# Transformer block with windowed pooling, dilated attention and squared-ReLU MLP

A Trainium2 kernel in Tile, and a series of changes to it. Each change is traced through the code, then its result is given.

The kernel walks a list `order` of 176 weight tiles, two steps per tile. Each step `s` splits the weights of step `s + AHEAD` into F32R high and low parts on ScalarE and VectorE, at even `s` streams a later tile through the sync queue into one of four `raw` slots, and lets TensorE accumulate hi·hi, hi·lo and lo·hi products in PSUM. When an output group ends, its `end` function evacuates the accumulator, and `at` queues the follow-up work (scores, transposes, pooling, norms) for later steps. Large buffers share single-slot tags of pool `big` (`setA`, `setB`, `v0`, `v1`, `late0`, `late1`), so a tile waits until every accessor of the slot's previous holder is done. Semaphores come from tracked reads and writes, and `tc.manual_schedule()` keeps the instructions of each engine in the order the code writes them.

## The reference

~~~python
import jax, jax.numpy as jnp
from jax import lax
import numpy as np
D_MODEL = 2048
BATCH = 1
SEQ = 256
DEPTH = 1
MIX_WIDTH = D_MODEL
POOL_WIDTH = MIX_WIDTH // 2
POOL_WINDOWS = (2, 4, 8, 16)
POOL_GROUP = POOL_WIDTH // len(POOL_WINDOWS)
ATTN_WIDTH = MIX_WIDTH - POOL_WIDTH
HEAD_DIM = 128
N_HEADS = ATTN_WIDTH // HEAD_DIM
DILATED_PATTERNS = ((128, 1), (512, 4), (2048, 16))
MAX_WINDOW = max(w for w, _ in DILATED_PATTERNS)
Q_BLOCK = 128
IN_WIDTH = POOL_WIDTH + 3 * ATTN_WIDTH
D_FF = 4 * D_MODEL
NORM_EPS = 1e-6
kernel_name = "hybrid_pool_dilated_attn_block"
def rmsnorm(x, g):
    xf = x.astype(jnp.float32)
    y = xf * lax.rsqrt(jnp.mean(xf * xf, axis=-1, keepdims=True) + NORM_EPS)
    return (y * g.astype(jnp.float32)).astype(x.dtype)
def alibi_slopes():
    return 2.0 ** (-8.0 * jnp.arange(1, N_HEADS + 1, dtype=jnp.float32) / N_HEADS)
def pool_mixer(u, pool_w, pool_scale):
    B, S, _ = u.shape
    uf = u.astype(jnp.float32)
    cs = jnp.cumsum(uf, axis=1)
    pos = jnp.arange(1, S + 1, dtype=jnp.float32)[None, :, None]
    diffs = []
    for g, w in enumerate(POOL_WINDOWS):
        c = cs[..., g * POOL_GROUP:(g + 1) * POOL_GROUP]
        trailing = c - jnp.pad(c, ((0, 0), (w, 0), (0, 0)))[:, :S]
        mean = trailing / jnp.minimum(pos, float(w))
        diffs.append(mean - uf[..., g * POOL_GROUP:(g + 1) * POOL_GROUP])
    d = jnp.stack(diffs, axis=2).astype(u.dtype)
    y = jnp.einsum('bsgc,gcf->bsgf', d, pool_w).reshape(B, S, POOL_WIDTH)
    return y * pool_scale
def dilated_attention(q, k, v, slopes):
    B, S, H, Dh = q.shape
    scale = Dh ** -0.5
    kp = jnp.pad(k, ((0, 0), (MAX_WINDOW, 0), (0, 0), (0, 0)))
    vp = jnp.pad(v, ((0, 0), (MAX_WINDOW, 0), (0, 0), (0, 0)))
    qi = jnp.arange(Q_BLOCK)
    def block(b0):
        qb = lax.dynamic_slice_in_dim(q, b0, Q_BLOCK, axis=1).astype(jnp.float32) * scale
        kwin = lax.dynamic_slice_in_dim(kp, b0, Q_BLOCK + MAX_WINDOW, axis=1)
        vwin = lax.dynamic_slice_in_dim(vp, b0, Q_BLOCK + MAX_WINDOW, axis=1)
        ms, dens, nums = [], [], []
        for window, dil in DILATED_PATTERNS:
            dist = jnp.arange(window // dil + 1) * dil
            idx = qi[:, None] + MAX_WINDOW - dist[None, :]
            valid = (b0 + qi)[:, None] >= dist[None, :]
            kg = jnp.take(kwin, idx, axis=1).astype(jnp.float32)
            vg = jnp.take(vwin, idx, axis=1).astype(jnp.float32)
            s = jnp.einsum('bqhd,bqjhd->bqhj', qb, kg)
            s = s - slopes[:, None] * dist.astype(jnp.float32)[None, :]
            s = jnp.where(valid[None, :, None, :], s, -jnp.inf)
            m = jnp.max(s, axis=-1)
            p = jnp.exp(s - m[..., None])
            ms.append(m)
            dens.append(jnp.sum(p, axis=-1))
            nums.append(jnp.einsum('bqhj,bqjhd->bqhd', p, vg))
        m_all = jnp.stack(ms)
        w = jnp.exp(m_all - jnp.max(m_all, axis=0))
        den = jnp.sum(w * jnp.stack(dens), axis=0)
        num = jnp.sum(w[..., None] * jnp.stack(nums), axis=0)
        return num / den[..., None]
    starts = jnp.arange(S // Q_BLOCK) * Q_BLOCK
    out = lax.map(block, starts)
    return out.transpose(1, 0, 2, 3, 4).reshape(B, S, H * Dh).astype(q.dtype)
def setup_inputs(seed: int = 0) -> dict:
    key = jax.random.key(seed)
    ks = jax.random.split(key, 12)
    f32 = jnp.float32
    x = jax.random.normal(ks[0], (BATCH, SEQ, D_MODEL), f32)
    norm_mix_g = 1.0 + 0.05 * jax.random.normal(ks[1], (DEPTH, D_MODEL), f32)
    w_in = jax.random.normal(ks[2], (DEPTH, D_MODEL, IN_WIDTH), f32) * D_MODEL ** -0.5
    pool_w = jax.random.normal(ks[3], (DEPTH, len(POOL_WINDOWS), POOL_GROUP, POOL_GROUP), f32) * POOL_GROUP ** -0.5
    pool_scale = 1.0 + 0.1 * jax.random.normal(ks[4], (DEPTH, POOL_WIDTH), f32)
    pool_out_norm_g = 1.0 + 0.05 * jax.random.normal(ks[5], (DEPTH, POOL_WIDTH), f32)
    attn_out_norm_g = 1.0 + 0.05 * jax.random.normal(ks[6], (DEPTH, ATTN_WIDTH), f32)
    w_out = jax.random.normal(ks[7], (DEPTH, MIX_WIDTH, D_MODEL), f32) * MIX_WIDTH ** -0.5
    norm_mlp_g = 1.0 + 0.05 * jax.random.normal(ks[8], (DEPTH, D_MODEL), f32)
    w_up = jax.random.normal(ks[9], (DEPTH, D_MODEL, D_FF), f32) * D_MODEL ** -0.5
    w_down = jax.random.normal(ks[10], (DEPTH, D_FF, D_MODEL), f32) * D_FF ** -0.5
    norm_final_g = 1.0 + 0.05 * jax.random.normal(ks[11], (D_MODEL,), f32)
    return {"x": x, "norm_mix_g": norm_mix_g, "w_in": w_in, "pool_w": pool_w,
            "pool_scale": pool_scale, "pool_out_norm_g": pool_out_norm_g,
            "attn_out_norm_g": attn_out_norm_g, "w_out": w_out, "norm_mlp_g": norm_mlp_g,
            "w_up": w_up, "w_down": w_down, "norm_final_g": norm_final_g}
def reference(x, norm_mix_g, w_in, pool_w, pool_scale, pool_out_norm_g, attn_out_norm_g,
              w_out, norm_mlp_g, w_up, w_down, norm_final_g):
    B, S, _ = x.shape
    slopes = alibi_slopes()
    for l in range(DEPTH):
        h = rmsnorm(x, norm_mix_g[l])
        proj = h @ w_in[l]
        u = proj[..., :POOL_WIDTH]
        qkv = proj[..., POOL_WIDTH:].reshape(B, S, 3, N_HEADS, HEAD_DIM)
        y_pool = rmsnorm(pool_mixer(u, pool_w[l], pool_scale[l]), pool_out_norm_g[l])
        y_attn = rmsnorm(dilated_attention(qkv[:, :, 0], qkv[:, :, 1], qkv[:, :, 2], slopes),
                         attn_out_norm_g[l])
        x = x + jnp.concatenate([y_pool, y_attn], axis=-1) @ w_out[l]
        h = rmsnorm(x, norm_mlp_g[l])
        x = x + jnp.square(jax.nn.relu(h @ w_up[l])) @ w_down[l]
    return rmsnorm(x, norm_final_g)
_drawn_inputs = setup_inputs
def setup_inputs(seed=0):
    import zlib
    import numpy as np
    out = dict(_drawn_inputs(seed))
    spreads = {}
    factors = {}
    for name, (base, spread) in spreads.items():
        noise = np.random.default_rng([zlib.crc32(name.encode()), seed]).standard_normal(out[name].shape)
        drawn = base * np.exp(spread * noise) if base else spread * noise
        out[name] = __import__('jax').numpy.asarray(drawn.astype(out[name].dtype))
    for name, factor in factors.items():
        out[name] = (out[name] * factor).astype(out[name].dtype)
    return out
~~~

## The kernel

This version passes the check below.

~~~python
from contextlib import ExitStack
import concourse.bass as bass
import concourse.tile as tile
from concourse import mybir
from concourse._compat import with_exitstack
F32 = mybir.dt.float32
F32R = mybir.dt.float32r
AF = mybir.ActivationFunctionType
OP = mybir.AluOpType
AX = mybir.AxisListType
P = 128
S = 256
TT = S // P
D = 2048
KT = D // P
POOL = 1024
HD = 128
GROUPS = 4
GW = POOL // GROUPS
DFF = 8192
CA = 512
CB = 256
EPS = 1e-6
SCALE = HD ** -0.5
AHEAD = 4
RAW_AHEAD = 3
@with_exitstack
def hybrid_block(ctx: ExitStack, tc: tile.TileContext, xT, x, w_v, w_qkp, w_out, w_up, w_down,
                 pool_w, pool_scale, g_mix, g_cat, g_mlp, g_final, ident_in, negdist_in, lncount_in, out):
    nc = tc.nc
    ctx.enter_context(tc.manual_schedule())
    const = ctx.enter_context(tc.tile_pool(name="const", bufs=1))
    big = ctx.enter_context(tc.tile_pool(name="big", bufs=1))
    wraw = ctx.enter_context(tc.tile_pool(name="wraw", bufs=RAW_AHEAD + 1))
    wsplit = ctx.enter_context(tc.tile_pool(name="wsplit", bufs=AHEAD + 1))
    work = ctx.enter_context(tc.tile_pool(name="work", bufs=2))
    small = ctx.enter_context(tc.tile_pool(name="small", bufs=2))
    ps_acc = ctx.enter_context(tc.tile_pool(name="ps_acc", bufs=2, space=bass.MemoryType.PSUM))
    ps_tp = ctx.enter_context(tc.tile_pool(name="ps_tp", bufs=2, space=bass.MemoryType.PSUM))
    ps_at = ctx.enter_context(tc.tile_pool(name="ps_at", bufs=1, space=bass.MemoryType.PSUM))
    st = {}
    warm = const.tile([P, 1], F32, name="warm")
    nc.vector.memset(warm, 1.0)
    nc.scalar.activation(warm, warm, AF.Sqrt)
    gmix = const.tile([P, KT], F32, name="gmix")
    nc.scalar.dma_start(gmix, g_mix)
    h_op = big.tile([P, KT, 2, S], F32R, name="h_op", tag="setA")
    x_in = big.tile([P, 2, KT * S], F32, name="x_in", tag="setB")
    xt = x_in[:, 0].rearrange("p (k s) -> p k s", k=KT)
    xrows = x_in[:, 1].rearrange("p (t d) -> p t d", t=TT)
    def put(op, kt, src, gain):
        nc.scalar.activation(op[:, kt, 0], src, AF.Copy, scale=gain)
        nc.vector.scalar_tensor_tensor(op[:, kt, 1], src, gain, op[:, kt, 0].bitcast(F32),
                                       op0=OP.mult, op1=OP.subtract)
    def rsqrt_mean(ssq, n, name):
        m = small.tile([P, TT], F32, name=name + "_m", tag="rs_m")
        nc.vector.tensor_scalar(m, ssq, 1.0 / n, EPS, op0=OP.mult, op1=OP.add)
        s = small.tile([P, TT], F32, name=name + "_s", tag="rs_s")
        nc.scalar.activation(s, m, AF.Sqrt)
        r0 = small.tile([P, TT], F32, name=name + "_r0", tag="rs_r0")
        nc.vector.reciprocal(r0, s)
        t = small.tile([P, TT], F32, name=name + "_t", tag="rs_t")
        nc.vector.tensor_tensor(t, r0, r0, op=OP.mult)
        nc.vector.tensor_tensor(t, t, m, op=OP.mult)
        nc.vector.tensor_scalar(t, t, -0.5, 1.5, op0=OP.mult, op1=OP.add)
        r = const.tile([P, TT], F32, name=name)
        nc.vector.tensor_tensor(r, r0, t, op=OP.mult)
        return r
    order = []
    raws, splits, accs, tasks = {}, {}, {}, {}
    def load(t, pieces=1):
        if t >= len(order):
            return
        raws[t] = wraw.tile([P, 2048], F32, name="raw")
        n = 2048 // pieces
        for i in range(pieces):
            nc.sync.dma_start(raws[t][:, i * n:(i + 1) * n], order[t]["w"][:, i * n:(i + 1) * n])
    def split(s, pieces=1):
        t, half = divmod(s, 2)
        if t >= len(order):
            return
        src = raws[t][:, half * 1024:(half + 1) * 1024]
        hi = wsplit.tile([P, 1024], F32R, name="w_hi")
        lo = wsplit.tile([P, 1024], F32R, name="w_lo")
        splits[s] = (hi, lo)
        n = 1024 // pieces
        for i in range(pieces):
            c = slice(i * n, (i + 1) * n)
            nc.scalar.activation(hi[:, c], src[:, c], AF.Copy)
            nc.vector.tensor_tensor(lo[:, c], src[:, c], hi[:, c].bitcast(F32), op=OP.subtract)
    def products(s):
        t, half = divmod(s, 2)
        o = order[t]
        if half == 0 and o["first"]:
            accs[o["key"]] = ps_acc.tile([P, 2, 512], F32, name="acc")
        acc = accs[o["key"]]
        op = o["operand"]()
        hi, lo = splits.pop(s)
        kts = o["kts"]
        kts = kts[half * len(kts) // 2:(half + 1) * len(kts) // 2]
        for i, kt in enumerate(kts):
            first = o["first"] and half == 0 and i == 0
            last = o["last"] and half == 1 and i == len(kts) - 1
            if o["form"] == "A":
                c = slice(i * CA, (i + 1) * CA)
                for tt in range(TT):
                    q = slice(tt * P, (tt + 1) * P)
                    nc.tensor.matmul(acc[:, tt], op[:, kt, 0, q], hi[:, c], start=first, stop=False)
                    nc.tensor.matmul(acc[:, tt], op[:, kt, 0, q], lo[:, c], start=False, stop=False)
                    nc.tensor.matmul(acc[:, tt], op[:, kt, 1, q], hi[:, c], start=False, stop=last)
            else:
                for b in range(2):
                    c = slice(i * CB + b * P, i * CB + (b + 1) * P)
                    nc.tensor.matmul(acc[:, b], hi[:, c], op[:, kt].rearrange("p a s -> p (a s)"),
                                     start=first, stop=False)
                    nc.tensor.matmul(acc[:, b, S:], lo[:, c], op[:, kt, 0], start=False, stop=last)
    def add_a(w, key, kqs, operand, end):
        for n, kq in enumerate(kqs):
            order.append(dict(form="A", w=w(kq), kts=[kq * 4 + i for i in range(4)], key=key, first=n == 0,
                              last=n == len(kqs) - 1, operand=operand, end=end if n == len(kqs) - 1 else None))
    def add_b(w, key, operand, end):
        for n in range(2):
            order.append(dict(form="B", w=w(n), kts=[n * 8 + i for i in range(8)], key=key, first=n == 0,
                              last=n == 1, operand=operand, end=end if n == 1 else None))
    def at(step, f, *a):
        tasks.setdefault(step, []).append((f, a))
    def joined(key):
        acc = accs.pop(key)
        cross = work.tile([P, 2, S], F32, name="cross", tag="cross")
        nc.scalar.activation(cross, acc[:, :, S:], AF.Copy)
        z = work.tile([P, 2, S], F32, name="z", tag="z")
        nc.vector.tensor_tensor(z, acc[:, :, :S], cross, op=OP.add)
        return z
    def stat_x(tt):
        if tt == 0:
            st["ssx"] = const.tile([P, TT], F32, name="ssx")
        t = xrows[:, tt]
        nc.scalar.activation(t, t, AF.Square, accum_out=st["ssx"][:, tt:tt + 1])
    def norm_x():
        st["rx"] = rsqrt_mean(st["ssx"], D, "rx")
    def spread_rx():
        p = ps_tp.tile([P, S], F32, name="tp")
        for tt in range(TT):
            nc.tensor.transpose(p[:, tt * P:(tt + 1) * P], st["rx"][:, tt:tt + 1].to_broadcast([P, P]), ident)
        st["rrow"] = const.tile([P, S], F32, name="rrow")
        nc.vector.tensor_copy(st["rrow"], p)
    def scaled(key):
        z = joined(key)
        nc.vector.tensor_tensor(z, z, st["rrow"][:, None, :].to_broadcast([P, 2, S]), op=OP.mult)
        return z
    def evac_qk(step, key):
        z = scaled(key)
        t = work.tile([P, 2, 2, S], F32R, name=key[0] + "T", tag=key[0] + "T", bufs=2 if key[0] == "q" else 1)
        st[key] = t
        nc.scalar.activation(t[:, :, 0], z, AF.Copy)
        nc.vector.tensor_tensor(t[:, :, 1], z, t[:, :, 0].bitcast(F32), op=OP.subtract)
        if key[0] == "k":
            for i in range(2):
                h = key[1] * 2 + i
                b = step + 2 + 3 * i
                at(b, scores, h)
                at(b + 3, turn_p, h)
                at(b + 5, weigh, h)
            if key[1] == 3:
                at(step + 11, square_sums, "attn")
    def evac_v(step, key):
        acc = accs.pop(key)
        t = big.tile([P, TT, 2, CA], F32R, name="v_parts", tag="v%d" % key[1])
        st[key] = t
        for tt in range(TT):
            r = st["rx"][:, tt:tt + 1]
            nc.scalar.activation(t[:, tt, 0], acc[:, tt], AF.Copy, scale=r)
            nc.vector.scalar_tensor_tensor(t[:, tt, 1], acc[:, tt], r, t[:, tt, 0].bitcast(F32),
                                           op0=OP.mult, op1=OP.subtract)
    def scores(h):
        q, k = st["q", h // 2][:, h % 2], st["k", h // 2][:, h % 2]
        bias = work.tile([P, 384], F32, name="bias", tag="bias", bufs=1)
        nc.vector.scalar_tensor_tensor(bias, negdist, 2.0 ** -(h + 1), lncount, op0=OP.mult, op1=OP.add)
        p = ps_at.tile([P, 384], F32, name="sc", tag="sc")
        for qs, n, c in ((slice(P, 2 * P), S, slice(0, S)), (slice(0, P), P, slice(S, S + P))):
            nc.tensor.matmul(p[:, c], q[:, 0, qs], k[:, 0, :n], start=True, stop=False)
            nc.tensor.matmul(p[:, c], q[:, 0, qs], k[:, 1, :n], start=False, stop=False)
            nc.tensor.matmul(p[:, c], q[:, 1, qs], k[:, 0, :n], start=False, stop=True)
        s = work.tile([P, 384], F32, name="s", tag="s", bufs=1)
        nc.vector.scalar_tensor_tensor(s, p, SCALE, bias, op0=OP.mult, op1=OP.add)
        m = small.tile([P, TT], F32, name="m", tag="m")
        nc.vector.tensor_reduce(m[:, 1:2], s[:, :S], axis=AX.X, op=OP.max, negate=True)
        nc.vector.tensor_reduce(m[:, 0:1], s[:, S:], axis=AX.X, op=OP.max, negate=True)
        den = small.tile([P, TT], F32, name="den", tag="den")
        e = work.tile([P, 384], F32, name="e", tag="e")
        nc.scalar.activation(e[:, :S], s[:, :S], AF.Exp, bias=m[:, 1:2], accum_out=den[:, 1:2])
        nc.scalar.activation(e[:, S:], s[:, S:], AF.Exp, bias=m[:, 0:1], accum_out=den[:, 0:1])
        rden = small.tile([P, TT], F32, name="rden", tag="rden")
        nc.vector.reciprocal(rden, den)
        nc.vector.tensor_scalar(e[:, :S], e[:, :S], rden[:, 1:2], None, op0=OP.mult)
        nc.vector.tensor_scalar(e[:, S:], e[:, S:], rden[:, 0:1], None, op0=OP.mult)
        st["e", h] = e
    def turn_p(h):
        e = st.pop(("e", h))
        p = ps_tp.tile([P, 384], F32, name="tp")
        for to, of in ((0, 2), (1, 0), (2, 1)):
            nc.tensor.transpose(p[:, to * P:(to + 1) * P], e[:, of * P:(of + 1) * P], ident)
        eT = work.tile([P, 2, 384], F32R, name="eT", tag="eT", bufs=1)
        nc.scalar.activation(eT[:, 0], p, AF.Copy)
        nc.vector.tensor_tensor(eT[:, 1], p, eT[:, 0].bitcast(F32), op=OP.subtract)
        st["eT", h] = eT
    def weigh(h):
        eT = st.pop(("eT", h))
        v = st["v", h // 4]
        c = slice(h % 4 * HD, (h % 4 + 1) * HD)
        p = ps_at.tile([P, S], F32, name="pv", tag="pv")
        for kt, o, e in ((0, slice(0, S), slice(0, S)), (1, slice(P, S), slice(S, S + P))):
            nc.tensor.matmul(p[:, o], v[:, kt, 0, c], eT[:, 0, e], start=kt == 0, stop=False)
            nc.tensor.matmul(p[:, o], v[:, kt, 0, c], eT[:, 1, e], start=False, stop=False)
            nc.tensor.matmul(p[:, o], v[:, kt, 1, c], eT[:, 0, e], start=False, stop=kt == 1)
        put(y_op(), 8 + h, p, gcat[:, 8 + h:9 + h])
        squares("attn", p, 1.0, h == 0)
    def y_op():
        if "y" not in st:
            st["y"] = big.tile([P, KT, 2, S], F32R, name="y_op", tag="setB")
        return st["y"]
    def squares(name, src, scale, first):
        if first:
            st["sq", name] = const.tile([P, S], F32, name="sq_" + name)
            nc.scalar.activation(st["sq", name], src, AF.Square, scale=scale)
        else:
            t = work.tile([P, S], F32, name="sqt", tag="sqt", bufs=1)
            nc.scalar.activation(t, src, AF.Square, scale=scale)
            nc.gpsimd.tensor_tensor(st["sq", name], st["sq", name], t, op=OP.add)
    def square_sums(name):
        p = ps_tp.tile([P, TT], F32, name="tp")
        for tt in range(TT):
            nc.tensor.matmul(p[:, tt:tt + 1], st["sq", name][:, tt * P:(tt + 1) * P], ones, start=True, stop=True)
        st["r", name] = rsqrt_mean(p, POOL, "r_" + name)
    def evac_pool(step, key):
        g = key[1]
        a = u = scaled(key)
        w = 1
        for n in range(g + 1):
            b = work.tile([P, 2, S], F32, name="win", tag="cross")
            nc.vector.tensor_tensor(b[:, :, w:], a[:, :, w:], a[:, :, :S - w], op=OP.add)
            nc.vector.tensor_copy(b[:, :, :w], a[:, :, :w])
            a, w = b, 2 * w
        nc.vector.tensor_tensor(a[:, :, :w], a[:, :, :w], rpos[:, None, :w].to_broadcast([P, 2, w]), op=OP.mult)
        nc.vector.tensor_scalar(a[:, :, w:], a[:, :, w:], 1.0 / w, None, op0=OP.mult)
        nc.vector.tensor_tensor(a, a, u, op=OP.subtract)
        d = work.tile([P, 2, 2, S], F32R, name="d", tag="qT")
        nc.scalar.activation(d[:, :, 0], a, AF.Copy)
        nc.vector.tensor_tensor(d[:, :, 1], a, d[:, :, 0].bitcast(F32), op=OP.subtract)
        def mix():
            for b in range(2):
                p = ps_at.tile([P, S], F32, name="sc", tag="sc")
                c = slice(b * P, (b + 1) * P)
                for k in range(2):
                    w_hi, w_lo = (part[:, (g * 2 + k) * GW:(g * 2 + k + 1) * GW][:, c] for part in st["pw"])
                    nc.tensor.matmul(p, w_hi, d[:, k, 0], start=k == 0, stop=False)
                    nc.tensor.matmul(p, w_hi, d[:, k, 1], start=False, stop=False)
                    nc.tensor.matmul(p, w_lo, d[:, k, 0], start=False, stop=k == 1)
                n = g * 2 + b
                put(y_op(), n, p, gpool[:, n:n + 1])
                squares("pool", p, psc[:, n:n + 1], n == 0)
        at(step + 4, mix)
        if g == GROUPS - 1:
            at(step + 7, square_sums, "pool")
    def h_operand():
        return h_op
    def pair(kind, n, base, f):
        add_b(lambda i: w_qkp[base + n, i], (kind, n), h_operand, f)
    for half in range(2):
        add_a(lambda kq, half=half: w_v[half, kq], ("v", half), range(4), h_operand, evac_v)
        for n in (2 * half, 2 * half + 1):
            pair("q", n, 4, evac_qk)
            pair("k", n, 8, evac_qk)
    for n in range(GROUPS):
        pair("p", n, 0, evac_pool)
    def load_rows():
        st["xr"] = [big.tile([P, D], F32, name="xr", tag="v%d" % tt) for tt in range(TT)]
        for tt in range(TT):
            nc.sync.dma_start(st["xr"][tt], x[tt * P:(tt + 1) * P, :])
    def evac_out(step, key):
        name, c = key
        acc = accs.pop(key)
        xr = st["xr"]
        cols = slice(c * CA, (c + 1) * CA)
        for tt in range(TT):
            nc.vector.scalar_tensor_tensor(xr[tt][:, cols], acc[:, tt], st["r", name][:, tt:tt + 1], xr[tt][:, cols],
                                           op0=OP.mult, op1=OP.add)
        if name == "attn":
            return
        if c == 0:
            st["x1"] = big.tile([P, KT, 2, S], F32R, name="x1_op", tag="setA")
        x1 = st["x1"]
        def turn(i):
            p = ps_tp.tile([P, 2, S], F32, name="tp")
            for b in range(2):
                k = c * 4 + 2 * i + b
                for tt in range(TT):
                    nc.tensor.transpose(p[:, b, tt * P:(tt + 1) * P], xr[tt][:, k * P:(k + 1) * P], ident)
            for b in range(2):
                k = c * 4 + 2 * i + b
                put(x1, k, p[:, b], gmlp[:, k:k + 1])
        at(step + 1, turn, 0)
        at(step + 1, turn, 1)
        at(step + 2, row_squares, "ss1", c)
        if c == 3:
            at(step + 6, norm_x1)
    def row_squares(name, c):
        if name not in st:
            st[name] = const.tile([P, TT, 4], F32, name=name)
        for tt in range(TT):
            junk = work.tile([P, CA], F32, name="junk", tag="cross")
            nc.scalar.activation(junk, st["xr"][tt][:, c * CA:(c + 1) * CA], AF.Square,
                                 accum_out=st[name][:, tt, c:c + 1])
    def row_norm(name):
        ss = small.tile([P, TT], F32, name=name + "_t", tag="ssf")
        nc.vector.tensor_reduce(ss, st[name], axis=AX.X, op=OP.add)
        return rsqrt_mean(ss, D, name + "_r")
    def norm_x1():
        r = row_norm("ss1")
        st["r1sq"] = const.tile([P, TT], F32, name="r1sq")
        nc.vector.tensor_tensor(st["r1sq"], r, r, op=OP.mult)
    n_in = 2 * len(order)
    for name, kqs in (("attn", (2, 3)), ("pool", (0, 1))):
        for c in range(4):
            add_a(lambda kq, c=c: w_out[c, kq], (name, c), kqs, y_op, evac_out)
    def evac_up(step, key):
        b, c = key[1:]
        if c == 0:
            st["act", b] = big.tile([P, KT, 2, S], F32R, name="act", tag="setB")
        act = st["act", b]
        z = joined(key)
        nc.vector.scalar_tensor_tensor(z, z, 0.0, z, op0=OP.max, op1=OP.mult)
        k = slice(2 * c, 2 * c + 2)
        nc.scalar.activation(act[:, k, 0], z, AF.Copy)
        nc.vector.tensor_tensor(act[:, k, 1], z, act[:, k, 0].bitcast(F32), op=OP.subtract)
    def evac_down(step, key):
        b, c = key[1:]
        acc = accs.pop(key)
        xr = st["xr"]
        cols = slice(c * CA, (c + 1) * CA)
        for tt in range(TT):
            nc.vector.scalar_tensor_tensor(xr[tt][:, cols], acc[:, tt], st["r1sq"][:, tt:tt + 1], xr[tt][:, cols],
                                           op0=OP.mult, op1=OP.add)
        if b == 3:
            row_squares("ss2", c)
            for tt in range(TT):
                nc.vector.tensor_tensor(xr[tt][:, cols], xr[tt][:, cols], st["gfin"][:, cols], op=OP.mult)
    for b in range(4):
        for c in range(8):
            add_b(lambda i, b=b, c=c: w_up[b * 8 + c, i], ("u", b, c), lambda: st["x1"], evac_up)
        for c in range(4):
            add_a(lambda kq, b=b, c=c: w_down[b, c, kq], ("d", b, c), range(4), lambda b=b: st["act", b], evac_down)
    def load_xT(k0, n):
        nc.sync.dma_start(xt[:, k0:k0 + n], xT[:, k0:k0 + n, :])
    def load_x(tt):
        nc.sync.dma_start(xrows[:, tt], x[tt * P:(tt + 1) * P, :])
    def put_xT(k0, n):
        for k in range(k0, k0 + n):
            put(h_op, k, xt[:, k], gmix[:, k:k + 1])
    load_xT(0, 2)
    load(0, pieces=4)
    load_xT(2, 2)
    load_xT(4, 4)
    load(1, pieces=2)
    load_xT(8, 4)
    load(2)
    load_xT(12, 4)
    load(3)
    load_x(0)
    put_xT(0, 1)
    split(0, pieces=2)
    put_xT(1, 3)
    split(1, pieces=2)
    put_xT(4, 4)
    split(2)
    split(3)
    put_xT(8, 4)
    at(0, put_xT, 12, 4)
    at(0, load_x, 1)
    at(3, stat_x, 0)
    at(5, stat_x, 1)
    at(5, norm_x)
    at(10, spread_rx)
    ident = const.tile([P, P], F32, name="ident")
    nc.gpsimd.dma_start(ident, ident_in)
    gcat = const.tile([P, KT], F32, name="gcat")
    nc.gpsimd.dma_start(gcat, g_cat)
    gmlp = const.tile([P, KT], F32, name="gmlp")
    nc.gpsimd.dma_start(gmlp, g_mlp)
    psc = const.tile([P, 8], F32, name="psc")
    nc.gpsimd.dma_start(psc, pool_scale)
    negdist = const.tile([P, 384], F32, name="negdist")
    nc.gpsimd.dma_start(negdist, negdist_in)
    lncount = const.tile([P, 384], F32, name="lncount")
    nc.gpsimd.dma_start(lncount, lncount_in)
    ones = const.tile([P, 1], F32, name="ones")
    nc.gpsimd.memset(ones, 1.0)
    rpos = const.tile([P, 16], F32, name="rpos")
    for n in range(16):
        nc.gpsimd.memset(rpos[:, n:n + 1], 1.0 / (n + 1))
    gpool = const.tile([P, 8], F32, name="gpool")
    nc.gpsimd.tensor_tensor(gpool, gcat[:, :8], psc, op=OP.mult)
    def load_pool_w():
        st["pw_raw"] = wraw.tile([P, 2048], F32, name="raw")
        nc.sync.dma_start(st["pw_raw"], pool_w)
    def split_pool_w():
        hi = big.tile([P, 2048], F32R, name="pw_hi", tag="late0")
        lo = big.tile([P, 2048], F32R, name="pw_lo", tag="late1")
        st["pw"] = hi, lo
        raw = st["pw_raw"]
        nc.scalar.activation(hi, raw, AF.Copy)
        nc.vector.tensor_tensor(lo, raw, hi.bitcast(F32), op=OP.subtract)
    def load_final():
        st["gfin"] = big.tile([P, D], F32, name="gfin", tag="late0")
        nc.gpsimd.dma_start(st["gfin"], g_final.to_broadcast([P, D]))
    at(30, load_pool_w)
    at(36, split_pool_w)
    at(n_in - 2, load_rows)
    at(n_in + 60, load_final)
    n_steps = 2 * len(order)
    for s in range(n_steps):
        split(s + AHEAD)
        if s % 2 == 0:
            load(s // 2 + RAW_AHEAD + 1)
        products(s)
        t, half = divmod(s, 2)
        if half == 1 and order[t]["end"]:
            order[t]["end"](s, order[t]["key"])
        for f, a in tasks.pop(s, ()):
            f(*a)
    for s in sorted(tasks):
        for f, a in tasks[s]:
            f(*a)
    xr = st["xr"]
    rf = row_norm("ss2")
    o = big.tile([P, D], F32, name="o", tag="late1")
    for tt in range(TT):
        for i in range(2):
            cols = slice(i * (D // 2), (i + 1) * (D // 2))
            dst = o[:, cols] if tt == 0 else xr[tt][:, cols]
            if i:
                nc.scalar.activation(dst, xr[tt][:, cols], AF.Copy, scale=rf[:, tt:tt + 1])
            else:
                nc.vector.tensor_scalar(dst, xr[tt][:, cols], rf[:, tt:tt + 1], None, op0=OP.mult)
            nc.sync.dma_start(out[tt * P:(tt + 1) * P, cols], dst)
def kernel(x, norm_mix_g, w_in, pool_w, pool_scale, pool_out_norm_g, attn_out_norm_g, w_out, norm_mlp_g,
           w_up, w_down, norm_final_g):
    import numpy as np
    import concourse.bacc as bacc
    from concourse.bass_utils import run_bass_kernel_spmd
    def tiles(w, k, c):
        rows, cols = w.shape
        return np.ascontiguousarray(
            w.reshape(rows // D, KT // k, k, P, cols // c, c).transpose(0, 4, 1, 3, 2, 5)
        ).reshape(rows // D, cols // c, KT // k, P, k * c)
    def columns(g):
        return np.ascontiguousarray(g.reshape(-1, P).T)
    i = np.arange(P)[:, None]
    dist = np.concatenate([P + i - np.arange(S)[None], i - np.arange(P)[None]], axis=1)
    count = (dist <= 128) * 1 + (dist % 4 == 0) + (dist % 16 == 0)
    count = np.where(dist >= 0, count, 0)
    lncount = np.where(count > 0, np.log(np.maximum(count, 1)), -1e30).astype(np.float32)
    x2 = np.asarray(x).reshape(S, D)
    w_in2 = np.asarray(w_in)[0]
    arrays = {
        "xT": np.ascontiguousarray(x2.T.reshape(KT, P, S).transpose(1, 0, 2)),
        "x": np.ascontiguousarray(x2),
        "w_v": tiles(w_in2[:, 3072:], 4, CA)[0],
        "w_qkp": tiles(w_in2[:, :3072], 8, CB)[0],
        "w_out": tiles(np.asarray(w_out)[0], 4, CA)[0],
        "w_up": tiles(np.asarray(w_up)[0], 8, CB)[0],
        "w_down": tiles(np.asarray(w_down)[0], 4, CA),
        "pool_w": np.ascontiguousarray(
            np.asarray(pool_w)[0].reshape(GROUPS, 2, P, GW).transpose(2, 0, 1, 3)).reshape(P, GROUPS * 2 * GW),
        "pool_scale": columns(np.asarray(pool_scale)[0]),
        "g_mix": columns(np.asarray(norm_mix_g)[0]),
        "g_cat": columns(np.concatenate([np.asarray(pool_out_norm_g)[0], np.asarray(attn_out_norm_g)[0]])),
        "g_mlp": columns(np.asarray(norm_mlp_g)[0]),
        "g_final": np.ascontiguousarray(np.asarray(norm_final_g).reshape(1, D)),
        "ident_in": np.eye(P, dtype=np.float32),
        "negdist_in": (-dist).astype(np.float32),
        "lncount_in": lncount,
    }
    nc = bacc.Bacc("TRN2", target_bir_lowering=False, num_devices=1)
    args = {n: nc.dram_tensor(n + "_dram", a.shape, mybir.dt.from_np(a.dtype), kind="ExternalInput").ap()
            for n, a in arrays.items()}
    out = nc.dram_tensor("out_dram", (S, D), F32, kind="ExternalOutput").ap()
    with tile.TileContext(nc) as tc:
        hybrid_block(tc, out=out, **args)
    r = run_bass_kernel_spmd(nc, [{n + "_dram": a for n, a in arrays.items()}], core_ids=[0])
    return r.results[0]["out_dram"].reshape(1, S, D)
~~~

## The check

Each version is built for the chip and then run in the instruction-level simulator with its race detector on. The run must end, and the outputs must be finite and agree with the reference within bounds. A version can fail by a data race (a PSUM bank conflict among them), a semaphore race, a deadlock, NaN or inf, wrong values, a read of memory that it has not written, or a refusal by the build. The simulator fills memory that was never written with NaN and refuses most reads of bytes that still belong to an earlier tile. Tile gives a tile its slot at its first write; tiles of one tag take their slots in the order in which the code first writes them, while other ready work may be reordered; a deadlock over slots is found when the kernel is built.

## Change 1, to the kernel above

~~~diff
--- before.py
+++ after.py
@@ -248,17 +248,18 @@
         nc.scalar.activation(d[:, :, 0], a, AF.Copy)
         nc.vector.tensor_tensor(d[:, :, 1], a, d[:, :, 0].bitcast(F32), op=OP.subtract)
         def mix():
+            p = ps_at.tile([P, 2, S], F32, name="sc", tag="sc")
             for b in range(2):
-                p = ps_at.tile([P, S], F32, name="sc", tag="sc")
-                c = slice(b * P, (b + 1) * P)
                 for k in range(2):
-                    w_hi, w_lo = (part[:, (g * 2 + k) * GW:(g * 2 + k + 1) * GW][:, c] for part in st["pw"])
-                    nc.tensor.matmul(p, w_hi, d[:, k, 0], start=k == 0, stop=False)
-                    nc.tensor.matmul(p, w_hi, d[:, k, 1], start=False, stop=False)
-                    nc.tensor.matmul(p, w_lo, d[:, k, 0], start=False, stop=k == 1)
+                    c = slice((g * 2 + k) * GW + b * P, (g * 2 + k) * GW + (b + 1) * P)
+                    w_hi, w_lo = (part[:, c] for part in st["pw"])
+                    nc.tensor.matmul(p[:, b], w_hi, d[:, k, 0], start=k == 0, stop=False)
+                    nc.tensor.matmul(p[:, b], w_hi, d[:, k, 1], start=False, stop=False)
+                    nc.tensor.matmul(p[:, b], w_lo, d[:, k, 0], start=False, stop=k == 1)
+            for b in range(2):
                 n = g * 2 + b
-                put(y_op(), n, p, gpool[:, n:n + 1])
-                squares("pool", p, psc[:, n:n + 1], n == 0)
+                put(y_op(), n, p[:, b], gpool[:, n:n + 1])
+                squares("pool", p[:, b], psc[:, n:n + 1], n == 0)
         at(step + 4, mix)
         if g == GROUPS - 1:
             at(step + 7, square_sums, "pool")
~~~

`mix` now accumulates both 128-column blocks into one PSUM tile of shape `[P, 2, S]` and evacuates them after all twelve matmuls, with the weight slice computed in a single step. Two things are to be checked: whether the start flag of the second block's group leaves the finished sums in `p[:, 0]` intact, and whether the slice `c` selects the intended columns of `st["pw"]`.

`p` is `[P, 2, S]` in F32, 2 × 256 × 4 = 2048 bytes per partition, so both blocks lie in one PSUM bank. The loop over `b` is outermost: six matmuls into `p[:, 0]` are issued before the `start=k == 0` matmul into `p[:, 1]`, and matmuls complete in program order. The Trainium skill, page "PSUM — Partial Sum Buffer", states that a starting matmul clears the written-bits of the whole bank and leaves the data. No later matmul of this call addresses `p[:, 0]`, so its cleared bits decide nothing, and `put` and `squares` read complete sums. The pools still take 4 + 2 + 2 = 8 banks.

The host lays `pool_w` out as `[P, g, k, GW]` with GW = 256, so the block of `g` and `k` begins at `(g * 2 + k) * GW`. The slice `c` starts `b * P` further and is 128 wide; the last one, at g = 3, k = 1, b = 1, covers 1920 to 2048. Its rows are the channels of `d[:, k]`, and its columns are output block `n = g * 2 + b`. The slice therefore selects the intended weights.

Verdict: it passes the check.

Result: the version passed the check.

## Change 2, to the kernel above

~~~diff
--- before.py
+++ after.py
@@ -433,7 +433,7 @@
             f(*a)
     xr = st["xr"]
     rf = row_norm("ss2")
-    o = big.tile([P, D], F32, name="o", tag="late1")
+    o = big.tile([P, D], F32, name="o", tag="v1")
     for tt in range(TT):
         for i in range(2):
             cols = slice(i * (D // 2), (i + 1) * (D // 2))
~~~

The final output tile `o` takes its slot under tag `v1` instead of `late1`. Two things are to be checked: whether the slot of `v1`, which also holds `xr[1]`, can be released before the first write to `o` needs it, and whether the writes and output DMAs of the `tt == 1` rows can run without waiting on `o`.

`load_rows` puts `xr[0]` under `v0` and `xr[1]` under `v1`, and `big` has `bufs=1`, so `xr[1]` holds the only slot of `v1`. The slot is free once every accessor of `xr[1]` is done. The last of these stand in the closing loop: for `tt == 1`, `dst` is `xr[tt][:, cols]`, scaled in place and then read by two output DMAs. The first write to `o` belongs to `tt == 0`, so the slot is still held when `o` asks for it.

`tc.manual_schedule()` keeps each engine in written order. On VectorE the `tensor_scalar` into `o[:, :1024]` stands before the one into `xr[1][:, :1024]`. On ScalarE the `activation` into `o[:, 1024:]` stands before the one into `xr[1][:, 1024:]`.

The circle closes: both writes to `o` wait for the single `v1` slot; the slot waits for the `tt == 1` scalings and their DMAs; those scalings wait in the same two queues behind the writes to `o`. Neither engine can advance, and the build finds a deadlock.

Verdict: it deadlocks.

Result: the version deadlocked.

~~~text
DeadlockException: Deadlock detected!
Tile o_7983 (needed by I-7986, InstActivation from kernel.py::442) is waiting for a slot of tag 'v1' of pool 'big' (bufs=1); all of that tag's slots are held by xr_2011.
If the tiles on a line above must be live at the same time, raise bufs= for their tag or give some of them another tag.
  line 488, in kernel: with tile.TileContext(nc) as tc:
~~~

## Change 3, on top of change 1

~~~diff
--- before.py
+++ after.py
@@ -138,6 +138,8 @@
         nc.scalar.activation(t, t, AF.Square, accum_out=st["ssx"][:, tt:tt + 1])
     def norm_x():
         st["rx"] = rsqrt_mean(st["ssx"], D, "rx")
+        st["rq"] = const.tile([P, TT], F32, name="rq")
+        nc.vector.tensor_scalar(st["rq"], st["rx"], SCALE, None, op0=OP.mult)
     def spread_rx():
         p = ps_tp.tile([P, S], F32, name="tp")
         for tt in range(TT):
@@ -149,7 +151,7 @@
         nc.vector.tensor_tensor(z, z, st["rrow"][:, None, :].to_broadcast([P, 2, S]), op=OP.mult)
         return z
     def evac_qk(step, key):
-        z = scaled(key)
+        z = scaled(key) if key[0] == "k" else joined(key)
         t = work.tile([P, 2, 2, S], F32R, name=key[0] + "T", tag=key[0] + "T", bufs=2 if key[0] == "q" else 1)
         st[key] = t
         nc.scalar.activation(t[:, :, 0], z, AF.Copy)
@@ -182,7 +184,9 @@
             nc.tensor.matmul(p[:, c], q[:, 0, qs], k[:, 1, :n], start=False, stop=False)
             nc.tensor.matmul(p[:, c], q[:, 1, qs], k[:, 0, :n], start=False, stop=True)
         s = work.tile([P, 384], F32, name="s", tag="s", bufs=1)
-        nc.vector.scalar_tensor_tensor(s, p, SCALE, bias, op0=OP.mult, op1=OP.add)
+        for tt, c in ((1, slice(0, S)), (0, slice(S, S + P))):
+            nc.vector.scalar_tensor_tensor(s[:, c], p[:, c], st["rq"][:, tt:tt + 1], bias[:, c],
+                                           op0=OP.mult, op1=OP.add)
         m = small.tile([P, TT], F32, name="m", tag="m")
         nc.vector.tensor_reduce(m[:, 1:2], s[:, :S], axis=AX.X, op=OP.max, negate=True)
         nc.vector.tensor_reduce(m[:, 0:1], s[:, S:], axis=AX.X, op=OP.max, negate=True)
@@ -265,15 +269,13 @@
             at(step + 7, square_sums, "pool")
     def h_operand():
         return h_op
-    def pair(kind, n, base, f):
-        add_b(lambda i: w_qkp[base + n, i], (kind, n), h_operand, f)
-    for half in range(2):
-        add_a(lambda kq, half=half: w_v[half, kq], ("v", half), range(4), h_operand, evac_v)
-        for n in (2 * half, 2 * half + 1):
-            pair("q", n, 4, evac_qk)
-            pair("k", n, 8, evac_qk)
-    for n in range(GROUPS):
-        pair("p", n, 0, evac_pool)
+    for kind, n in (("v", 0), ("q", 0), ("k", 0), ("p", 0), ("q", 1), ("k", 1), ("p", 1), ("v", 1),
+                    ("p", 2), ("q", 2), ("k", 2), ("p", 3), ("q", 3), ("k", 3)):
+        if kind == "v":
+            add_a(lambda kq, n=n: w_v[n, kq], ("v", n), range(4), h_operand, evac_v)
+        else:
+            base, f = {"p": (0, evac_pool), "q": (4, evac_qk), "k": (8, evac_qk)}[kind]
+            add_b(lambda i, n=base + n: w_qkp[n, i], (kind, n), h_operand, f)
     def load_rows():
         st["xr"] = [big.tile([P, D], F32, name="xr", tag="v%d" % tt) for tt in range(TT)]
         for tt in range(TT):
@@ -286,7 +288,7 @@
         for tt in range(TT):
             nc.vector.scalar_tensor_tensor(xr[tt][:, cols], acc[:, tt], st["r", name][:, tt:tt + 1], xr[tt][:, cols],
                                            op0=OP.mult, op1=OP.add)
-        if name == "attn":
+        if name == "pool":
             return
         if c == 0:
             st["x1"] = big.tile([P, KT, 2, S], F32R, name="x1_op", tag="setA")
@@ -321,7 +323,7 @@
         st["r1sq"] = const.tile([P, TT], F32, name="r1sq")
         nc.vector.tensor_tensor(st["r1sq"], r, r, op=OP.mult)
     n_in = 2 * len(order)
-    for name, kqs in (("attn", (2, 3)), ("pool", (0, 1))):
+    for name, kqs in (("pool", (0, 1)), ("attn", (2, 3))):
         for c in range(4):
             add_a(lambda kq, c=c: w_out[c, kq], (name, c), kqs, y_op, evac_out)
     def evac_up(step, key):
@@ -404,18 +406,20 @@
     def load_pool_w():
         st["pw_raw"] = wraw.tile([P, 2048], F32, name="raw")
         nc.sync.dma_start(st["pw_raw"], pool_w)
-    def split_pool_w():
-        hi = big.tile([P, 2048], F32R, name="pw_hi", tag="late0")
-        lo = big.tile([P, 2048], F32R, name="pw_lo", tag="late1")
-        st["pw"] = hi, lo
-        raw = st["pw_raw"]
-        nc.scalar.activation(hi, raw, AF.Copy)
-        nc.vector.tensor_tensor(lo, raw, hi.bitcast(F32), op=OP.subtract)
+    def split_pool_w(half):
+        if half == 0:
+            st["pw"] = (big.tile([P, 2048], F32R, name="pw_hi", tag="late0"),
+                        big.tile([P, 2048], F32R, name="pw_lo", tag="late1"))
+        c = slice(half * 1024, (half + 1) * 1024)
+        hi, lo = (part[:, c] for part in st["pw"])
+        nc.scalar.activation(hi, st["pw_raw"][:, c], AF.Copy)
+        nc.vector.tensor_tensor(lo, st["pw_raw"][:, c], hi.bitcast(F32), op=OP.subtract)
     def load_final():
         st["gfin"] = big.tile([P, D], F32, name="gfin", tag="late0")
         nc.gpsimd.dma_start(st["gfin"], g_final.to_broadcast([P, D]))
-    at(30, load_pool_w)
-    at(36, split_pool_w)
+    at(8, load_pool_w)
+    at(14, split_pool_w, 0)
+    at(16, split_pool_w, 1)
     at(n_in - 2, load_rows)
     at(n_in + 60, load_final)
     n_steps = 2 * len(order)
~~~

The input projections are interleaved, the query norm factor moves into `scores` as `rq`, the pool weights load earlier and split in halves, and the `pool` output pass precedes `attn`. Two things are to be checked: whether `weigh` can release `v1` without waiting on any `evac_out` that needs `xr[1]`, and whether the `raw` slot of `pw_raw` is released for the later `load` that reuses it.

In the new list `("k", 3)` fills entries 30 and 31 and ends at step 63. Its heads follow: `scores(6)` at 65, `turn_p(6)` at 68, `weigh(6)` at 70, `weigh(7)` at 73. Heads 4 to 7 read `st["v", 1]`, the `v_parts` tile holding the only slot of `v1`. `load_rows` at step 62 issues the DMA into `xr[1]`, also tagged `v1`, so that DMA waits for `weigh(7)`.

The first pool group ends at step 67, and its `evac_out` adds into `xr[1]` on VectorE. Behind it in that queue stands the step 68 subtraction into `eT[:, 1]` for head 6. The Trainium skill, page "TensorE: Matmul & The Clock Gate", calls the VectorE queue strict FIFO. So the DMA waits for `weigh`, `weigh(6)` for `eT`, `eT` for `evac_out`, and `evac_out` for the DMA: a deadlock.

The `raw` slots are sound. `raws[t]` ends with `split(2t + 1)` at step 2t − 3. Beside `pw_raw`, loads 9 to 12 take the slots of 6 to 9, left at steps 9, 11, 13 and 15, and `split_pool_w(1)` ends `pw_raw` at step 16.

Verdict: it deadlocks.

Result: the version deadlocked.

~~~text
DeadlockException: Deadlock detected!
Tile xr_1979 (needed by I-1981, InstDMACopy from kernel.py::282) is waiting for a slot of tag 'v1' of pool 'big' (bufs=1); all of that tag's slots are held by v_parts_1288.
If the tiles on a line above must be live at the same time, raise bufs= for their tag or give some of them another tag.
  line 493, in kernel: with tile.TileContext(nc) as tc:
~~~

## Change 4, on top of change 1

~~~diff
--- before.py
+++ after.py
@@ -138,6 +138,8 @@
         nc.scalar.activation(t, t, AF.Square, accum_out=st["ssx"][:, tt:tt + 1])
     def norm_x():
         st["rx"] = rsqrt_mean(st["ssx"], D, "rx")
+        st["rq"] = const.tile([P, TT], F32, name="rq")
+        nc.vector.tensor_scalar(st["rq"], st["rx"], SCALE, None, op0=OP.mult)
     def spread_rx():
         p = ps_tp.tile([P, S], F32, name="tp")
         for tt in range(TT):
@@ -149,7 +151,7 @@
         nc.vector.tensor_tensor(z, z, st["rrow"][:, None, :].to_broadcast([P, 2, S]), op=OP.mult)
         return z
     def evac_qk(step, key):
-        z = scaled(key)
+        z = scaled(key) if key[0] == "k" else joined(key)
         t = work.tile([P, 2, 2, S], F32R, name=key[0] + "T", tag=key[0] + "T", bufs=2 if key[0] == "q" else 1)
         st[key] = t
         nc.scalar.activation(t[:, :, 0], z, AF.Copy)
@@ -182,7 +184,9 @@
             nc.tensor.matmul(p[:, c], q[:, 0, qs], k[:, 1, :n], start=False, stop=False)
             nc.tensor.matmul(p[:, c], q[:, 1, qs], k[:, 0, :n], start=False, stop=True)
         s = work.tile([P, 384], F32, name="s", tag="s", bufs=1)
-        nc.vector.scalar_tensor_tensor(s, p, SCALE, bias, op0=OP.mult, op1=OP.add)
+        for tt, c in ((1, slice(0, S)), (0, slice(S, S + P))):
+            nc.vector.scalar_tensor_tensor(s[:, c], p[:, c], st["rq"][:, tt:tt + 1], bias[:, c],
+                                           op0=OP.mult, op1=OP.add)
         m = small.tile([P, TT], F32, name="m", tag="m")
         nc.vector.tensor_reduce(m[:, 1:2], s[:, :S], axis=AX.X, op=OP.max, negate=True)
         nc.vector.tensor_reduce(m[:, 0:1], s[:, S:], axis=AX.X, op=OP.max, negate=True)
@@ -265,17 +269,15 @@
             at(step + 7, square_sums, "pool")
     def h_operand():
         return h_op
-    def pair(kind, n, base, f):
-        add_b(lambda i: w_qkp[base + n, i], (kind, n), h_operand, f)
-    for half in range(2):
-        add_a(lambda kq, half=half: w_v[half, kq], ("v", half), range(4), h_operand, evac_v)
-        for n in (2 * half, 2 * half + 1):
-            pair("q", n, 4, evac_qk)
-            pair("k", n, 8, evac_qk)
-    for n in range(GROUPS):
-        pair("p", n, 0, evac_pool)
+    for kind, n in (("v", 0), ("q", 0), ("k", 0), ("p", 0), ("q", 1), ("k", 1), ("p", 1), ("v", 1),
+                    ("p", 2), ("q", 2), ("k", 2), ("p", 3), ("q", 3), ("k", 3)):
+        if kind == "v":
+            add_a(lambda kq, n=n: w_v[n, kq], ("v", n), range(4), h_operand, evac_v)
+        else:
+            base, f = {"p": (0, evac_pool), "q": (4, evac_qk), "k": (8, evac_qk)}[kind]
+            add_b(lambda i, n=base + n: w_qkp[n, i], (kind, n), h_operand, f)
     def load_rows():
-        st["xr"] = [big.tile([P, D], F32, name="xr", tag="v%d" % tt) for tt in range(TT)]
+        st["xr"] = [big.tile([P, D], F32, name="xr", tag="late%d" % tt) for tt in range(TT)]
         for tt in range(TT):
             nc.sync.dma_start(st["xr"][tt], x[tt * P:(tt + 1) * P, :])
     def evac_out(step, key):
@@ -286,7 +288,7 @@
         for tt in range(TT):
             nc.vector.scalar_tensor_tensor(xr[tt][:, cols], acc[:, tt], st["r", name][:, tt:tt + 1], xr[tt][:, cols],
                                            op0=OP.mult, op1=OP.add)
-        if name == "attn":
+        if name == "pool":
             return
         if c == 0:
             st["x1"] = big.tile([P, KT, 2, S], F32R, name="x1_op", tag="setA")
@@ -321,7 +323,7 @@
         st["r1sq"] = const.tile([P, TT], F32, name="r1sq")
         nc.vector.tensor_tensor(st["r1sq"], r, r, op=OP.mult)
     n_in = 2 * len(order)
-    for name, kqs in (("attn", (2, 3)), ("pool", (0, 1))):
+    for name, kqs in (("pool", (0, 1)), ("attn", (2, 3))):
         for c in range(4):
             add_a(lambda kq, c=c: w_out[c, kq], (name, c), kqs, y_op, evac_out)
     def evac_up(step, key):
@@ -404,18 +406,20 @@
     def load_pool_w():
         st["pw_raw"] = wraw.tile([P, 2048], F32, name="raw")
         nc.sync.dma_start(st["pw_raw"], pool_w)
-    def split_pool_w():
-        hi = big.tile([P, 2048], F32R, name="pw_hi", tag="late0")
-        lo = big.tile([P, 2048], F32R, name="pw_lo", tag="late1")
-        st["pw"] = hi, lo
-        raw = st["pw_raw"]
-        nc.scalar.activation(hi, raw, AF.Copy)
-        nc.vector.tensor_tensor(lo, raw, hi.bitcast(F32), op=OP.subtract)
+    def split_pool_w(half):
+        if half == 0:
+            st["pw"] = (big.tile([P, 2048], F32R, name="pw_hi", tag="late0"),
+                        big.tile([P, 2048], F32R, name="pw_lo", tag="late1"))
+        c = slice(half * 1024, (half + 1) * 1024)
+        hi, lo = (part[:, c] for part in st["pw"])
+        nc.scalar.activation(hi, st["pw_raw"][:, c], AF.Copy)
+        nc.vector.tensor_tensor(lo, st["pw_raw"][:, c], hi.bitcast(F32), op=OP.subtract)
     def load_final():
-        st["gfin"] = big.tile([P, D], F32, name="gfin", tag="late0")
+        st["gfin"] = big.tile([P, D], F32, name="gfin", tag="v0")
         nc.gpsimd.dma_start(st["gfin"], g_final.to_broadcast([P, D]))
-    at(30, load_pool_w)
-    at(36, split_pool_w)
+    at(11, load_pool_w)
+    at(14, split_pool_w, 0)
+    at(16, split_pool_w, 1)
     at(n_in - 2, load_rows)
     at(n_in + 60, load_final)
     n_steps = 2 * len(order)
@@ -434,7 +438,7 @@
             f(*a)
     xr = st["xr"]
     rf = row_norm("ss2")
-    o = big.tile([P, D], F32, name="o", tag="late1")
+    o = big.tile([P, D], F32, name="o", tag="v1")
     for tt in range(TT):
         for i in range(2):
             cols = slice(i * (D // 2), (i + 1) * (D // 2))
~~~

Projections are interleaved, `rq` scales the scores, pool weights load earlier and split in halves, the `pool` output pass comes first, and `xr`, `gfin` and `o` change tags. Two things are to be checked: whether `mix` has finished with `pw_hi` and `pw_lo` before `xr` needs `late0` and `late1`, and whether `rq` restores, for each query row, the factor no longer applied in `evac_qk`.

`("p", 3)` fills entries 26 and 27 and ends at step 55, so its `mix`, the last reader of `pw_hi` and `pw_lo`, runs at step 59. `load_rows` issues the DMAs into `late0` and `late1` at step 62. Nothing up to step 59 reads `xr`; its first reader is `evac_out` at step 67. The DMAs therefore wait only for work that can finish. The other tags hold too: `weigh(3)` leaves `v0` at step 37, long before `gfin` at 124, and `weigh(7)` leaves `v1` at 73, before `o`. `pw_raw` takes the `raw` slot that raw 6 left at step 9 and ends at step 16, while loads 10 to 12 take the slots of raws 7 to 9. Each `q` or `d` tile of tag `qT` replaces one whose last `scores` or `mix` was issued at an earlier step.

`evac_qk` now takes `joined` for queries, so query row r lacks its factor rx[r], while keys still get `rrow`. In `scores`, columns 0 to 256 hold queries `slice(P, 2 * P)`, rows of tt = 1, and columns 256 to 384 hold queries 0 to 128, tt = 0. The loop pairs exactly these with `st["rq"][:, tt:tt + 1]`, which is rx times `SCALE` per partition.

Each score is thus the raw product times rx of its row and `SCALE`. `rq` is made at step 5, before `scores(0)` at step 17. The pool pass comes first and returns, so `turn` reads full sums.

Verdict: it passes the check.

Result: the version passed the check.

## Change 5, on top of change 4

~~~diff
--- before.py
+++ after.py
@@ -438,7 +438,7 @@
             f(*a)
     xr = st["xr"]
     rf = row_norm("ss2")
-    o = big.tile([P, D], F32, name="o", tag="v1")
+    o = big.tile([P, D], F32, name="o", tag="late1")
     for tt in range(TT):
         for i in range(2):
             cols = slice(i * (D // 2), (i + 1) * (D // 2))
~~~

The final output tile `o` takes its slot under tag `late1` instead of `v1`. Two things are to be checked: whether the slot of `late1`, where `load_rows` placed `xr[1]`, can be released before the first write to `o` needs it, and whether the scaling and output DMAs of the `tt == 1` rows can complete without waiting on `o`.

In the version it starts from, `load_rows` gives `xr[1]` the tag `late1`, and `big` has one slot per tag. That slot becomes free when the last accessor of `xr[1]` ends. For `tt == 1` the closing loop sets `dst` to `xr[tt][:, cols]`, so `xr[1]` is rescaled in place in two halves and then read by two DMAs to `out`. The first write to `o` comes earlier, for `tt == 0`, when all four of these accesses are still ahead. The slot cannot be given to `o` at that point.

The `tt == 1` scalings read no byte of `o`, yet they share its queues. Under `tc.manual_schedule()` VectorE holds the `tensor_scalar` into `o[:, :1024]` ahead of the one into `xr[1]`, and ScalarE holds the `activation` into `o[:, 1024:]` ahead of its own `xr[1]` half.

Step by step: `o` waits for the slot of `late1`, the slot waits for the `tt == 1` scalings and DMAs, and the scalings wait behind the two stalled writes to `o`. Neither engine can move, so the build reports a deadlock.

Verdict: it deadlocks.

Result: the version deadlocked.

~~~text
DeadlockException: Deadlock detected!
Tile o_7987 (needed by I-7990, InstActivation from kernel.py::447) is waiting for a slot of tag 'late1' of pool 'big' (bufs=1); all of that tag's slots are held by xr_1979.
If the tiles on a line above must be live at the same time, raise bufs= for their tag or give some of them another tag.
  line 493, in kernel: with tile.TileContext(nc) as tc:
~~~

## Change 6, on top of change 4

~~~diff
--- before.py
+++ after.py
@@ -415,7 +415,7 @@
         nc.scalar.activation(hi, st["pw_raw"][:, c], AF.Copy)
         nc.vector.tensor_tensor(lo, st["pw_raw"][:, c], hi.bitcast(F32), op=OP.subtract)
     def load_final():
-        st["gfin"] = big.tile([P, D], F32, name="gfin", tag="v0")
+        st["gfin"] = big.tile([P, D], F32, name="gfin", tag="late0")
         nc.gpsimd.dma_start(st["gfin"], g_final.to_broadcast([P, D]))
     at(11, load_pool_w)
     at(14, split_pool_w, 0)
~~~

`load_final` places the broadcast gain `gfin` under tag `late0` instead of `v0`. Two things are to be checked: whether the slot of `late0`, where `load_rows` placed `xr[0]`, can be released before the DMA into `gfin` needs it, and whether `gfin` can be loaded before `evac_down` multiplies the rows of `xr` by it.

`load_rows` gave `xr[0]` the tag `late0` at step 62, and `big` has one slot per tag. `load_final` at step 124 asks for that slot. `xr[0]` is still read and written by every later `evac_down`, and read by the closing loop. Its slot stays held through all of them, so the DMA into `gfin` waits for work far behind step 124.

The fourth MLP block starts its down products at entry 48 + 3 × 32 + 16 = 160, and the first column group ends at step 327. There `evac_down` runs `nc.vector.tensor_tensor(xr[tt][:, cols], xr[tt][:, cols], st["gfin"][:, cols], op=OP.mult)` for tt = 0. This instruction accesses `xr[0]` and reads `gfin`. It waits for the DMA, the DMA waits for the `late0` slot, and the slot waits for this instruction.

VectorE stops at that multiply, so the subtraction of `split(332)` behind it never runs. Splits 332 to 336 then hold all five `w_hi` slots, and raw tiles 166 to 169 hold all four `raw` slots. Loading and splitting stall as well, and the build ends in deadlock.

Verdict: it deadlocks.

Result: the version deadlocked.

~~~text
DeadlockException: Deadlock detected!
Tile gfin_3466 (needed by I-3467, InstDMACopy from kernel.py::419) is waiting for a slot of tag 'late0' of pool 'big' (bufs=1); all of that tag's slots are held by xr_1978.
Tile raw_7635 (needed by I-7636, InstDMACopy from kernel.py::77) is waiting for a slot of tag 'raw' (without tag= or offset=, a tile's tag is its name) of pool 'wraw' (bufs=4); all of that tag's slots are held by raw_7489, raw_7523, raw_7566, raw_7601.
Tile w_hi_7649 (needed by I-7651, InstActivation from kernel.py::89) is waiting for a slot of tag 'w_hi' (without tag= or offset=, a tile's tag is its name) of pool 'wsplit' (bufs=5); all of that tag's slots are held by w_hi_7562, w_hi_7581, w_hi_7597, w_hi_7615, w_hi_7631.
[cut]
~~~

## Change 7, on top of change 1

~~~diff
--- before.py
+++ after.py
@@ -404,18 +404,20 @@
     def load_pool_w():
         st["pw_raw"] = wraw.tile([P, 2048], F32, name="raw")
         nc.sync.dma_start(st["pw_raw"], pool_w)
-    def split_pool_w():
-        hi = big.tile([P, 2048], F32R, name="pw_hi", tag="late0")
-        lo = big.tile([P, 2048], F32R, name="pw_lo", tag="late1")
-        st["pw"] = hi, lo
-        raw = st["pw_raw"]
-        nc.scalar.activation(hi, raw, AF.Copy)
-        nc.vector.tensor_tensor(lo, raw, hi.bitcast(F32), op=OP.subtract)
+    def split_pool_w(half):
+        if half == 0:
+            st["pw"] = (big.tile([P, 2048], F32R, name="pw_hi", tag="late0"),
+                        big.tile([P, 2048], F32R, name="pw_lo", tag="late1"))
+        c = slice(half * 1024, (half + 1) * 1024)
+        hi, lo = (part[:, c] for part in st["pw"])
+        nc.scalar.activation(hi, st["pw_raw"][:, c], AF.Copy)
+        nc.vector.tensor_tensor(lo, st["pw_raw"][:, c], hi.bitcast(F32), op=OP.subtract)
     def load_final():
-        st["gfin"] = big.tile([P, D], F32, name="gfin", tag="late0")
+        st["gfin"] = big.tile([P, D], F32, name="gfin", tag="v0")
         nc.gpsimd.dma_start(st["gfin"], g_final.to_broadcast([P, D]))
-    at(30, load_pool_w)
-    at(36, split_pool_w)
+    at(11, load_pool_w)
+    at(14, split_pool_w, 0)
+    at(16, split_pool_w, 1)
     at(n_in - 2, load_rows)
     at(n_in + 60, load_final)
     n_steps = 2 * len(order)
~~~

The pool weights are loaded at step 11 and split in two halves at steps 14 and 16, and `gfin` moves from tag `late0` to `v0`. Two things are to be checked: whether `pw_raw` is released in time for the later `load` that reuses its `raw` slot, and whether the occupant of `v0` can be released before `gfin` needs that slot.

`raws[t]` is last read by `split(2t + 1)`, issued at step 2t − 3, and `wraw` has four slots. `load_pool_w` at step 11 follows `load(9)`, so `pw_raw` takes the slot that raw 6 left at step 9, beside raws 7, 8 and 9. Loads 10, 11 and 12 at steps 12, 14 and 16 follow raws 7, 8 and 9, released at steps 11, 13 and 15. `split_pool_w(1)` at step 16 ends `pw_raw` before `load(13)` at step 18. This place holds.

`load_rows` still tags `xr[0]` as `v0`, which has one slot, from step 62. `load_final` asks for that slot at step 124. The first down group of the last block ends at step 327, and there `evac_down` multiplies `xr[0]` by `st["gfin"]` on VectorE.

That multiply waits for the DMA into `gfin`, the DMA waits for the slot of `v0`, and the slot waits for the multiply, which is an accessor of `xr[0]`. VectorE stands still, splits 332 to 336 fill the five `w_hi` slots, raws 166 to 169 fill the four `raw` slots, and the build finds the deadlock.

Verdict: it deadlocks.

Result: the version deadlocked.

~~~text
DeadlockException: Deadlock detected!
Tile gfin_3460 (needed by I-3461, InstDMACopy from kernel.py::417) is waiting for a slot of tag 'v0' of pool 'big' (bufs=1); all of that tag's slots are held by xr_2010.
Tile raw_7629 (needed by I-7630, InstDMACopy from kernel.py::77) is waiting for a slot of tag 'raw' (without tag= or offset=, a tile's tag is its name) of pool 'wraw' (bufs=4); all of that tag's slots are held by raw_7483, raw_7517, raw_7560, raw_7595.
Tile w_hi_7643 (needed by I-7645, InstActivation from kernel.py::89) is waiting for a slot of tag 'w_hi' (without tag= or offset=, a tile's tag is its name) of pool 'wsplit' (bufs=5); all of that tag's slots are held by w_hi_7556, w_hi_7575, w_hi_7591, w_hi_7609, w_hi_7625.
[cut]
~~~
